# A change to a kernel

A Trainium2 kernel in Tile. Each change is traced through the code before it is run; then its result is given, and at the end why.

## The inputs

From the reference program:

~~~python
D_MODEL = 1024
BATCH = 1
SEQ = 1024
DEPTH = 1
EPS = 1e-6
CONV_WIDTH = 4
N_BRANCHES = 3
GMLP_WIDTH = D_MODEL
GMLP_GROUPS = 8
GMLP_GROUP_DIM = GMLP_WIDTH // GMLP_GROUPS
GMLP_CHUNK = 128
LRU_WIDTH = D_MODEL
LRU_HEADS = 8
LRU_HEAD_DIM = LRU_WIDTH // LRU_HEADS
LRU_C = 8.0
SSD_WIDTH = D_MODEL
SSD_HEAD_DIM = 64
SSD_HEADS = SSD_WIDTH // SSD_HEAD_DIM
SSD_GROUPS = 4
SSD_HEADS_PER_GROUP = SSD_HEADS // SSD_GROUPS
SSD_STATE = 128
SSD_CHUNK = 128
SSD_CONV_DIM = SSD_WIDTH + 2 * SSD_GROUPS * SSD_STATE
MLP_HIDDEN = 4 * D_MODEL
GMLP_IN = 2 * GMLP_WIDTH
LRU_IN = 2 * LRU_WIDTH
SSD_IN = SSD_WIDTH + SSD_CONV_DIM + SSD_HEADS
GATE_IN = N_BRANCHES * D_MODEL
D_IN = GMLP_IN + LRU_IN + SSD_IN + GATE_IN
SPLIT_POINTS = (GMLP_IN,
                GMLP_IN + LRU_IN,
                GMLP_IN + LRU_IN + SSD_WIDTH,
                GMLP_IN + LRU_IN + SSD_WIDTH + SSD_CONV_DIM,
                GMLP_IN + LRU_IN + SSD_IN)
~~~

The reference program's inputs, by name, type and shape:

~~~text
x: float32 [1, 1024, 1024]
norm_mix_g: float32 [1, 1024]
w_in: float32 [1, 1024, 10256]
b_gate: float32 [1, 3, 1024]
gmlp_ln_g: float32 [1, 1024]
gmlp_ln_b: float32 [1, 1024]
gmlp_w_s: float32 [1, 8, 128, 128]
gmlp_b_s: float32 [1, 8, 128]
lru_conv_w: float32 [1, 4, 1024]
lru_conv_b: float32 [1, 1024]
lru_w_r: float32 [1, 8, 128, 128]
lru_b_r: float32 [1, 1024]
lru_w_i: float32 [1, 8, 128, 128]
lru_b_i: float32 [1, 1024]
lru_lambda: float32 [1, 1024]
ssd_conv_w: float32 [1, 4, 2048]
ssd_conv_b: float32 [1, 2048]
ssd_dt_bias: float32 [1, 16]
ssd_a_log: float32 [1, 16]
ssd_d: float32 [1, 16]
ssd_norm_g: float32 [1, 1024]
w_branch_a: float32 [1, 1024, 1024]
w_branch_b: float32 [1, 1024, 1024]
w_branch_c: float32 [1, 1024, 1024]
w_out: float32 [1, 1024, 1024]
norm_mlp_g: float32 [1, 1024]
w_mlp_up: float32 [1, 1024, 4096]
w_mlp_down: float32 [1, 4096, 1024]
final_norm_g: float32 [1024]
~~~

## The kernel

This version passes the check below. Parts that the changes do not touch are left out, as marked.

~~~python
from contextlib import ExitStack
import concourse.bass as bass
import concourse.tile as tile
from concourse import mybir
from concourse._compat import with_exitstack
from concourse.masks import make_identity
F32 = mybir.dt.float32
F32R = mybir.dt.float32r
I32 = mybir.dt.int32
AF = mybir.ActivationFunctionType
ALU = mybir.AluOpType
ENG = mybir.EngineType
IN_ORDER = {ENG.PE, ENG.Activation}
P = 128
T = 1024
D = 1024
KD = D // P
NCH = T // P
HF = 512
EPS = 1e-6
GELU_C = 0.044715
GELU_S = 0.7978845608028654
C_U, C_V, C_XB, C_GATE, C_Z, C_XBC, C_DT, C_G = 0, 1024, 2048, 3072, 4096, 5120, 7168, 7184
VBLOCKS = ((678, 346, False), (0, 340, True), (340, 338, False))
SPACER = 32
WARM = 18
AHEAD = 2
@with_exitstack
def trunk_kernel(ctx: ExitStack, tc: tile.TileContext, x, norm_mix_g, w_in, b_gate, gmlp_ln_g, gmlp_ln_b,
# ... lines 30 to 36 left out
    base = ctx.enter_context(tc.tile_pool(name="base", bufs=1))
    wp = ctx.enter_context(tc.tile_pool(name="w", bufs=6))
    rawp = ctx.enter_context(tc.tile_pool(name="raw", bufs=2))
    small = ctx.enter_context(tc.tile_pool(name="small", bufs=1))
    auxp = ctx.enter_context(tc.tile_pool(name="auxps", bufs=4, space=bass.MemoryType.PSUM))
    wide = ExitStack()
    first = ExitStack()
    rowsp = first.enter_context(tc.tile_pool(name="rowsps", bufs=4, space=bass.MemoryType.PSUM))
    dram = ctx.enter_context(tc.tile_pool(name="scratch", bufs=1, space=bass.MemoryType.DRAM))
    normed = ExitStack()
    xp = normed.enter_context(tc.tile_pool(name="xn", bufs=16, side="right"))
    acts = ExitStack()
    pools = [acts.enter_context(tc.tile_pool(name="act", bufs=15))]
    mixers, vectors = ExitStack(), ExitStack()
    halfp = mixers.enter_context(tc.tile_pool(name="half", bufs=16))
    lrup = vectors.enter_context(tc.tile_pool(name="lruw", bufs=1))
    const = vectors.enter_context(tc.tile_pool(name="const", bufs=1))
    uid = [0]
    def nm(s):
        uid[0] += 1
        return f"{s}_{uid[0]}"
    def act(shape=(P, T), dt=F32):
        return pools[0].tile(list(shape), dt, tag="act", name=nm("a"))
    def half_(shape=(P, HF), dt=F32):
        return halfp.tile(list(shape), dt, tag="half", name=nm("h"))
    def aux():
        return auxp.tile([P, HF], F32, tag="aux", name=nm("aux"))
    def sm(n, tag, dt=F32, bufs=None):
        return small.tile([P, n], dt, tag=tag, name=nm(tag), bufs=bufs)
    sm(SPACER, "spacer")
    tt = nc.vector.tensor_tensor
    stt = nc.vector.scalar_tensor_tensor
    ts = nc.vector.tensor_scalar
    actv = nc.scalar.activation
    mm = nc.tensor.matmul
    def hsl(h):
        return slice(h * HF, h * HF + HF)
    def v_load(bi, k2, pool):
        c0, n, has_dt = VBLOCKS[bi]
        raw = pool.tile([P, 2, HF], F32, tag="raw", name=nm("raw")) if pool else act((P, 2, HF))
        rsl = slice(k2 * 256, k2 * 256 + 256)
        nc.sync.dma_start(out=raw[:, :, :n], in_=w_in[rsl, C_V + c0:C_V + c0 + n].rearrange("(k p) e -> p k e", p=P))
        if has_dt:
            nc.sync.dma_start(out=raw[:, :, n:n + 16], in_=w_in[rsl, C_DT:C_DT + 16].rearrange("(k p) e -> p k e", p=P))
        return raw
    def rsqrt_col(dst, v, scale, e):
        nh, r, q = sm(1, "rsq_v", bufs=2), sm(1, "rsq_r", bufs=2), sm(1, "rsq_q", bufs=2)
        ts(out=r, in0=v, scalar1=scale, scalar2=e, op0=ALU.mult, op1=ALU.add)
        ts(out=nh, in0=r, scalar1=-0.5, scalar2=None, op0=ALU.mult)
        ts(out=r.bitcast(I32), in0=r.bitcast(I32), scalar1=-0.5, scalar2=float(0x5F3759DF), op0=ALU.mult, op1=ALU.add)
        for i in range(3):
            stt(out=q, in0=r, scalar=nh, in1=r, op0=ALU.mult, op1=ALU.mult)
            stt(out=(dst if i == 2 else r), in0=q, scalar=1.5, in1=r, op0=ALU.add, op1=ALU.mult)
    def rsqrt_cols(dst, v, scale, e):
        n = v.shape[-1]
        nh, r, q = (sm(4, f"rsqn_{i}")[:, :n] for i in "vrq")
        ts(out=r, in0=v, scalar1=scale, scalar2=e, op0=ALU.mult, op1=ALU.add)
        ts(out=nh, in0=r, scalar1=-0.5, scalar2=None, op0=ALU.mult)
        ts(out=r.bitcast(I32), in0=r.bitcast(I32), scalar1=-0.5, scalar2=float(0x5F3759DF), op0=ALU.mult, op1=ALU.add)
        gtt, gts = nc.gpsimd.tensor_tensor, nc.gpsimd.tensor_scalar
        for i in range(3):
            gtt(out=q, in0=r, in1=r, op=ALU.mult)
            gtt(out=q, in0=q, in1=nh, op=ALU.mult)
            gts(out=q, in0=q, scalar1=1.0, scalar2=1.5, op0=ALU.mult, op1=ALU.add)
            gtt(out=(dst if i == 2 else r), in0=q, in1=r, op=ALU.mult)
    def split(dst_hi, dst_lo, src, eng=None, cast=None):
        if cast:
            cast.tensor_copy(out=dst_hi, in_=src)
        else:
            actv(dst_hi, src, AF.Copy)
        (eng or nc.vector).tensor_tensor(out=dst_lo, in0=src, in1=dst_hi.bitcast(F32), op=ALU.subtract)
    class Pairs:
        def __init__(self, *new):
            self.t, self.new = {}, new
        def tile(self, part, half, kp):
            if (part, half, kp) not in self.t:
                self.t[part, half, kp] = self.new[half % len(self.new)]((P, 2, 4, P), F32R)
            return self.t[part, half, kp]
        def rhs(self, part, k, half):
            return self.tile(part, half, k // 2)[:, k % 2]
        def tok(self, part, k, c):
            return self.tile(part, c // 4, k // 2)[:, k % 2, c % 4]
    class Whole:
        def __init__(self, hi, lo):
            self.p = (hi, lo)
        def rhs(self, part, k, half):
            return self.p[part][k][:, hsl(half)]
    def transpose_rows(row):
        ps = [rowsp.tile([P, HF], F32, tag="rps", name=nm("rps")) for _ in range(2)]
        for k in range(KD):
            nc.tensor.transpose(out=ps[k // 4][:, k % 4 * P:(k % 4 + 1) * P], in_=row[:, k * P:(k + 1) * P], identity=ident)
        return ps
    def x_high(ps, c, q):
        for k in range(4 * q, 4 * q + 4):
            actv(X.tok(0, k, c), ps[q][:, k % 4 * P:(k % 4 + 1) * P], AF.Identity, scale=g2c[:, k:k + 1])
    def x_low(ps, c, q):
        for k in range(4 * q, 4 * q + 4):
            stt(out=X.tok(1, k, c), in0=ps[q][:, k % 4 * P:(k % 4 + 1) * P], scalar=g2c[:, k:k + 1],
                in1=X.tok(0, k, c).bitcast(F32), op0=ALU.mult, op1=ALU.subtract)
    def w_pair(in_w):
        if not in_w:
            return act((P, 2, HF), F32R), act((P, 2, HF), F32R)
        return [wp.tile([P, 2, HF], F32R, tag="w", name=nm("wb")) for _ in range(2)]
# ... lines 140 to 155 left out
    X = Pairs(lambda shape, dt_: xp.tile(list(shape), dt_, tag="xn", name=nm("xn")))
    def load_rows(rws, parts):
        r = 0
        for a in parts:
            nc.sync.dma_start(out=rws[r:r + a.shape[0], :P], in_=a)
            r += a.shape[0]
    def columns(name, rws, n, pool=const):
        ps = aux()
        nc.tensor.transpose(out=ps[:, :n], in_=rws[:n, :P], identity=ident[:n, :n])
        cols = pool.tile([P, n], F32, name=name)
        nc.vector.tensor_copy(out=cols, in_=ps[:, :n])
        return cols
    def rows_of(a):
        return a.rearrange("(n p) -> n p", p=P)
# ... lines 170 to 173 left out
        stt(out=na, in0=v, scalar=-1.0, in1=v, op0=ALU.mult, op1=ALU.min)
        actv(na, na, AF.Exp)
        ts(out=z, in0=na, scalar1=2.0, scalar2=None, op0=ALU.add)
        nc.vector.reciprocal(out=z, in_=z)
        tt(out=z, in0=na, in1=z, op=ALU.mult)
        tt(out=z2, in0=z, in1=z, op=ALU.mult)
        ts(out=p, in0=z2, scalar1=2.0 / 17, scalar2=2.0 / 15, op0=ALU.mult, op1=ALU.add)
# ... lines 181 to 183 left out
        tt(out=p, in0=p, in1=z, op=ALU.mult)
        stt(out=dst, in0=v, scalar=0.0, in1=p, op0=ALU.max, op1=ALU.add)
    def gelu2(dst, ps, w):
        sq = act()[:, :w]
        actv(sq, ps, AF.Square)
        stt(out=sq, in0=sq, scalar=1.0 / GELU_C, in1=ps, op0=ALU.add, op1=ALU.mult)
        actv(sq, sq, AF.Tanh, scale=GELU_S * GELU_C)
        stt(out=dst, in0=sq, scalar=1.0, in1=ps, op0=ALU.add, op1=ALU.mult)
    dtb = const.tile([P, 16], F32, name="dtb")
    al = const.tile([P, 16], F32, name="al")
    dtr = const.tile([P, NCH, 16], F32, name="dtr")
    dcol = const.tile([P, 8], F32, name="dcol")
    bs = const.tile([P, 8, P], F32, name="bs")
    wT = const.tile([P, 8, P], F32, name="wT")
    acs = const.tile([P, P], F32, name="acs")
    nacs = const.tile([P, P], F32, name="nacs")
    v2 = [None] * NCH
    v_raw = [[None] * 4 for _ in VBLOCKS]
    def v_matmuls(bi, wk, c, ps, ks):
        c0, n, has_dt = VBLOCKS[bi]
        nt = n + (16 if has_dt else 0)
        for k in ks:
            for i, (a, w) in enumerate(((0, 0), (0, 1), (1, 0))):
                mm(ps[:, :nt], X.tok(a, k, c), wk[k][w], start=(k == 0 and i == 0), stop=(k == KD - 1 and i == 2))
    def v_chunk(bi, wk, c):
        c0, n, has_dt = VBLOCKS[bi]
        nt = n + (16 if has_dt else 0)
        ps = aux()
        v_matmuls(bi, wk, c, ps, range(KD))
        gelu2(v2[c][:, c0:c0 + n], ps[:, :n], n)
        if has_dt:
            tt(out=dtr[:, c, :], in0=ps[:, n:nt], in1=dtb, op=ALU.add)
    def v_block(bi, wk):
        for c in range(NCH):
            v_chunk(bi, wk, c)
    def gelu_in(c):
        c0, n, _ = VBLOCKS[0]
        ps, sq = v_ps[c], act()[:, :n]
        actv(sq, ps[:, :n], AF.Square)
        stt(out=sq, in0=sq, scalar=1.0 / GELU_C, in1=ps[:, :n], op0=ALU.add, op1=ALU.mult)
        return sq
    def gelu_out(c, sq):
        c0, n, _ = VBLOCKS[0]
        actv(sq, sq, AF.Tanh, scale=GELU_S * GELU_C)
        stt(out=v2[c][:, c0:c0 + n], in0=sq, scalar=1.0, in1=v_ps[c][:, :n], op0=ALU.add, op1=ALU.mult)
    with tc.manual_schedule():
        rows, v_ps, xt = [], [None] * NCH, [None] * NCH
        def row_load(c):
            rows.append(act())
            nc.sync.dma_start(out=rows[c], in_=x[c * P:(c + 1) * P, :])
# ... lines 234 to 244 left out
        ident = base.tile([P, P], F32, name="ident")
        make_identity(nc, ident)
        ones = base.tile([P, P], F32, name="ones")
        nc.vector.memset(ones, 1.0)
        tri = const.tile([P, P], F32, name="tri")
        nc.gpsimd.affine_select(out=tri, in_=ones, pattern=[[1, P]], compare_op=ALU.is_ge, fill=0.0,
                                base=0, channel_multiplier=-1)
        g2c = base.tile([P, 2 * KD], F32, name="g2c")
        eps4 = base.tile([P, 1], F32, name="eps4")
# ... lines 254 to 256 left out
        def row_sum(c):
            actv(v2[NCH - 1], rows[c], AF.Square, accum_out=ss[:, c:c + 1])
        def row_root(a, b):
            (rsqrt_cols if a else rsqrt_col)(rs[:, a:b], ss[:, a:b], 1.0 / D, EPS)
        def row_scale(c, pool=False):
            if pool:
                nc.gpsimd.tensor_scalar(out=rows[c], in0=rows[c], scalar1=rs[:, c:c + 1], scalar2=0.0, op0=ALU.mult, op1=ALU.add)
            else:
                ts(out=rows[c], in0=rows[c], scalar1=rs[:, c:c + 1], scalar2=None, op0=ALU.mult)
        def v_start(c, ks):
            if ks[0] == 0:
                v_ps[c] = aux()
            v_matmuls(0, wv0, c, v_ps[c], ks)
# ... lines 270 to 351 left out
    mainp = wide.enter_context(tc.tile_pool(name="mainps", bufs=2, space=bass.MemoryType.PSUM))
    va = columns("va", acs, P, base)
    BG, LNG, LNB, LCB, LBR, LBI, LAM, SNG, SCB, LCW = 0, 24, 32, 40, 48, 56, 64, 72, 80, 96
    vb = columns("vb", nacs, 64)
    vh = base.tile([P, P], F32, name="vh")
    ts(out=vh, in0=va, scalar1=0.5, scalar2=None, op0=ALU.mult)
    scw = const.tile([P, 64], F32, name="scw")
    ts(out=scw, in0=vb, scalar1=0.5, scalar2=None, op0=ALU.mult)
    nlam = const.tile([P, 8], F32, name="nlam")
    ts(out=nlam, in0=va[:, LAM:LAM + 8], scalar1=-1.0, scalar2=None, op0=ALU.mult)
    spl = const.tile([P, 8], F32, name="spl")
    softplus(spl, nlam)
    s1 = const.tile([P, 8], F32, name="s1")
    ts(out=s1, in0=spl, scalar1=-2.0, scalar2=None, op0=ALU.mult)
    s2 = const.tile([P, 8], F32, name="s2")
    ts(out=s2, in0=spl, scalar1=-4.0, scalar2=None, op0=ALU.mult)
    wps = [aux() for _ in range(2)]
    for i in range(8):
# ... lines 370 to 375 left out
    for q in range(2):
# ... lines 377 to 379 left out
        for i in range(4):
            g = q * 4 + i
            stt(out=bs[:, g, :], in0=ps[:, i * P:(i + 1) * P], scalar=vh[:, LNB + g:LNB + g + 1], in1=bs[:, g, :], op0=ALU.mult, op1=ALU.add)
    wv2 = v_weights(2)
    v_block(1, wv1)
    sub = ALU.subtract
    def w4(shape=(P, T), dt=F32):
        return wp.tile(list(shape), dt, tag="w", name=nm("wt"))
    def r4(shape=(P, T), dt=F32):
        return rawp.tile(list(shape), dt, tag="raw", name=nm("rt"))
    def seventh(ps, lhs, rhs, new):
        n = 0
        for kk in range(4):
            for l, r in ((0, 0), (0, 1), (1, 0)):
                mm(ps, lhs[l][kk], rhs[r][kk], start=(new and n == 0), stop=(n == 11), skip_group_check=not new)
                n += 1
    class Weights:
        def __init__(self, src, col, new):
            self.new = new
            self.a, self.b = r4((P, KD, P)), act((P, KD, P))
            for t, c0 in ((self.a, col), (self.b, col + P)):
                nc.sync.dma_start(out=t, in_=src[:, c0:c0 + P].rearrange("(k p) e -> p k e", p=P))
            self.op = {}
        def both(self, names, t):
            hi, lo = self.new((P, KD, P), F32R), self.new((P, KD, P), F32R)
            split(hi, lo, t)
            for i, n in enumerate(names):
                self.op[n] = [[p[:, 4 * i + kk, :] for kk in range(4)] for p in (hi, lo)]
        def cast1(self):
            self.both(("A11", "A12"), self.a)
        def sums1(self):
            self.s12, self.s34 = act((P, KD, P)), act((P, KD, P))
            tt(out=self.s12[:, 0:4], in0=self.b[:, 0:4], in1=self.b[:, 4:8], op=ALU.add)
            tt(out=self.s34[:, 0:4], in0=self.a[:, 0:4], in1=self.b[:, 0:4], op=sub)
        def sums2(self):
            tt(out=self.s12[:, 4:8], in0=self.s12[:, 0:4], in1=self.a[:, 0:4], op=sub)
            tt(out=self.s34[:, 4:8], in0=self.a[:, 4:8], in1=self.s12[:, 4:8], op=sub)
        def cast12(self):
            self.both(("S1", "S2"), self.s12)
        def cast34(self):
            self.both(("S3", "S4"), self.s34)
        def cast22(self):
            t = act((P, KD, P), F32R)
            split(t[:, 0:4], t[:, 4:8], self.b[:, 4:8])
            self.op["A22"] = [[t[:, 4 * p + kk, :] for kk in range(4)] for p in range(2)]
    def wtile(src):
        raw = rawp.tile([P, KD, P], F32, tag="raw", name=nm("raw"))
        nc.sync.dma_start(out=raw, in_=src.rearrange("(k p) e -> p k e", p=P))
        hi = wp.tile([P, KD, P], F32R, tag="w", name=nm("wh"))
        lo = wp.tile([P, KD, P], F32R, tag="w", name=nm("wl"))
        actv(hi, raw, AF.Copy)
        actv(lo, hi.bitcast(F32), AF.Copy, scale=-1.0)
        nc.gpsimd.dma_start(out=lo, in_=raw, accum_op=ALU.add)
        return hi, lo
    queue, ready, pending = [], [], []
    def unit(src, a, post):
        queue.append((src, a, post))
    def later(gen):
        pending.append(gen)
    def step():
        for g_ in list(pending):
            try:
                next(g_)
            except StopIteration:
                pending.remove(g_)
    def ahead(n):
        while len(ready) < min(n, len(queue)):
            ready.append(wtile(queue[len(ready)][0]))
    def product(ps, w, a, halves=(0, 1)):
        n = 0
        for k in range(KD):
            for wi, ai in ((0, 0), (0, 1), (1, 0)):
                for h in halves:
                    mm(ps[:, hsl(h)], w[wi][:, k, :], a.rhs(ai, k, h), start=(n == 0), stop=(n == 3 * KD - 1))
                n += 1
    def one_unit():
        ahead(AHEAD + 1)
        src, a, post = queue.pop(0)
        w = ready.pop(0)
        ps = mainp.tile([P, T], F32, tag="ps", name=nm("ps"))
        product(ps, w, a)
        post(ps)
        step()
    def run():
        while queue:
            one_unit()
    def unit_in(col, post):
        unit(w_in[:, col:col + P], X, post)
    def conv(dst, ps, taps, bias):
        actv(dst, ps, AF.Identity, scale=taps[3], bias=bias)
        for j in (1, 2, 3):
            stt(out=dst[:, j:], in0=ps[:, :T - j], scalar=taps[3 - j], in1=dst[:, j:], op0=ALU.mult, op1=ALU.add)
    yd = {b: dram.tile([KD, P, T], F32, name=f"y{b}_d") for b in "abc"}
    gd = [dram.tile([KD, P, T], F32, name=f"g{b}_d") for b in range(3)]
    yr_d = dram.tile([KD, P, T], F32, name="yr_d")
    hr_d = dram.tile([KD, P, T], F32, name="hr_d")
    dt = const.tile([P, NCH, 16], F32, name="dt")
    na = const.tile([P, 16], F32, name="na")
    adt = const.tile([P, NCH, 16], F32, name="adt")
    etot = const.tile([P, P], F32, name="etot")
    w2 = const.tile([P, NCH, 16], F32, name="w2")
    acs_d = dram.tile([2, P, P], F32, name="acs_d")
    acs_v = acs_d.rearrange("t (c h) l -> t c h l", h=16)
    def dt_stages():
        softplus(dt.rearrange("p c h -> p (c h)"), dtr.rearrange("p c h -> p (c h)"))
        tc.keep_in_program_order(actv(na, al, AF.Exp))
        ts(out=adt, in0=dt, scalar1=-1.0, scalar2=None, op0=ALU.mult)
        tt(out=adt, in0=adt, in1=na.unsqueeze(1).to_broadcast([P, NCH, 16]), op=ALU.mult)
        yield
        adt_f = adt.rearrange("p c h -> p (c h)")
        ps_a = aux()
        mm(ps_a[:, :P], tri, adt_f, start=True, stop=True)
        mm(ps_a[:, P:2 * P], ones, adt_f, start=True, stop=True)
        nc.vector.tensor_copy(out=acs, in_=ps_a[:, :P])
        actv(etot, ps_a[:, P:2 * P], AF.Exp)
        w2f = w2.rearrange("p c h -> p (c h)")
        tt(out=w2f, in0=ps_a[:, P:2 * P], in1=acs, op=ALU.subtract)
        actv(w2f, w2f, AF.Exp)
        tt(out=w2f, in0=w2f, in1=dt.rearrange("p c h -> p (c h)"), op=ALU.mult)
        yield
        ps_t = aux()
        nc.tensor.transpose(out=ps_t[:, :P], in_=acs, identity=ident)
        acsT = act((P, 2, P))
        nc.vector.tensor_copy(out=acsT[:, 0, :], in_=ps_t[:, :P])
        actv(acsT[:, 1, :], ps_t[:, :P], AF.Exp)
        nc.gpsimd.dma_start(out=acs_d.rearrange("t r l -> r t l"), in_=acsT)
        yield
    decays = dt_stages()
    next(decays)
    later(decays)
    def ssd_units(g):
        S = {}
        def xbc(key, ct):
            def post(ps):
                c = act()
                conv(c, ps, [scw[:, j * 16 + ct:j * 16 + ct + 1] for j in range(4)], vh[:, SCB + ct:SCB + ct + 1])
                t = act()
                actv(t, c, AF.Tanh)
                stt(out=c, in0=t, scalar=1.0, in1=c, op0=ALU.add, op1=ALU.mult)
                S[key] = c
                if key == "x1":
                    later(ssd_stages(g, S))
            unit_in(C_XBC + ct * P, post)
        xbc("b", 8 + g)
        xbc("c", 12 + g)
        xbc("x0", 2 * g)
        xbc("x1", 2 * g + 1)
    def ssd_stages(g, S):
# ... lines 528 to 531 left out
        def tok(c):
            return slice(c * P, (c + 1) * P)
        def rows_in(half):
            for q in (2 * half, 2 * half + 1):
                e = E[q] = act((P, 2, 4, P))
                for cc in range(2):
                    nc.gpsimd.dma_start(out=e[:, cc], in_=acs_v[0, 2 * q + cc, hs, :].partition_broadcast(P))
        def s1_(half):
# ... lines 540 to 563 left out
            for q in (2 * half, 2 * half + 1):
                e = E[q]
                for cc in range(2):
                    for h in range(4):
                        col = (2 * q + cc) * 16 + 4 * g + h
                        actv(e[:, cc, h, :], e[:, cc, h, :], AF.Relu, scale=-1.0, bias=acs[:, col:col + 1])
                actv(e, e, AF.Exp, scale=-1.0)
                for cc in range(2):
                    i = (2 * q + cc) % 4
                    tt(out=e[:, cc], in0=e[:, cc], in1=cbm[:, i].unsqueeze(1).to_broadcast([P, 4, P]), op=ALU.mult)
        def s2_(half):
            for q in (2 * half, 2 * half + 1):
# ... lines 576 to 581 left out
                for cc in range(2):
# ... lines 583 to 588 left out
                    for h in range(4):
                        col = c * 16 + 4 * g + h
                        o = slice(h * 64, h * 64 + 64)
                        stt(out=dst[:, o], in0=pv[q][:, cc, o], scalar=etot[:, col:col + 1],
                            in1=st[:, cc * 256 + h * 64:cc * 256 + h * 64 + 64], op0=ALU.mult, op1=ALU.add)
        def s3_(half):
            tk = hsl(half)
            for j in range(2):
# ... lines 597 to 606 left out
                tt(out=y, in0=yi, in1=y, op=ALU.add)
                stt(out=y, in0=Xf[j][:, tk], scalar=dcol[:, 2 * g + j:2 * g + j + 1], in1=y, op0=ALU.mult, op1=ALU.add)
                nc.gpsimd.dma_start(out=yr_d[2 * g + j][:, tk], in_=y)
        rows_in(0)
        yield
        s1_(0)
        yield
        s2_(0)
        yield
        s3_(0)
        rows_in(1)
        yield
        s1_(1)
        yield
        s2_(1)
        yield
        s3_(1)
    PLAIN = 6
    def lru_units(h):
        S = {}
        def post_x(ps):
            xb = S["xb"] = act()
            conv(xb, ps, [va[:, LCW + j * 8 + h:LCW + j * 8 + h + 1] for j in range(4)], va[:, LCB + h:LCB + h + 1])
            wraw = lrup.tile([P, 256], F32, tag="lr", name=nm("lr"))
            tc.keep_in_program_order(nc.sync.dma_start(out=wraw[:, :P], in_=lru_w_r[0, h]))
            tc.keep_in_program_order(nc.sync.dma_start(out=wraw[:, P:], in_=lru_w_i[0, h]))
            S["w"] = [lrup.tile([P, 256], F32R, tag=f"lw{i}", name=nm("lw")) for i in range(2)]
            split(S["w"][0], S["w"][1], wraw)
            S["xs"] = []
            for half in range(2):
                p_ = half_(dt=F32R), half_(dt=F32R)
                split(p_[0], p_[1], xb[:, hsl(half)])
                S["xs"].append(p_)
            if h < PLAIN:
                later(stages(False))
            elif h == 7:
                v_group(0)
        def post_g(ps):
            S["g2"] = act()
            gelu2(S["g2"], ps, T)
            later(stages(True))
        def stages(gated):
            if not gated:
                yield
            xb, w = S["xb"], S["w"]
            y = act()
            for half in range(2):
                tk = hsl(half)
                tri_ = []
                for q in range(2):
                    ps = aux()
                    for n, (wi, ai) in enumerate(((0, 0), (0, 1), (1, 0))):
                        mm(ps, w[wi][:, q * P:(q + 1) * P], S["xs"][half][ai], start=(n == 0), stop=(n == 2))
                    t = half_()
                    o = (LBR, LBI)[q] + h
                    actv(t, ps, AF.Tanh, scale=0.5, bias=vh[:, o:o + 1])
                    tri_.append(t)
                tr, ti = tri_
                m = half_()
                actv(m, tr, AF.Exp, scale=s2[:, h:h + 1], bias=s2[:, h:h + 1])
                actv(tr, tr, AF.Tanh, scale=s1[:, h:h + 1], bias=s1[:, h:h + 1])
                stt(out=m, in0=m, scalar=1.0, in1=tr, op0=ALU.add, op1=ALU.mult)
                stt(out=tr, in0=m, scalar=2.0, in1=m, op0=ALU.add, op1=ALU.mult)
                nc.gpsimd.tensor_scalar(out=m, in0=m, scalar1=1.0, scalar2=1.0, op0=ALU.mult, op1=ALU.add)
                actv(tr, tr, AF.Sqrt, scale=-1.0 / 16)
                stt(out=ti, in0=ti, scalar=1.0, in1=xb[:, tk], op0=ALU.add, op1=ALU.mult)
                nc.gpsimd.tensor_tensor(out=ti, in0=ti, in1=tr, op=ALU.mult)
                nc.vector.tensor_tensor_scan(out=y[:, tk], data0=m, data1=ti, initial=(0.0 if half == 0 else y[:, HF - 1:HF]),
                                             op0=ALU.mult, op1=ALU.add)
            if gated:
                nc.gpsimd.tensor_tensor(out=S["g2"], in0=y, in1=S["g2"], op=ALU.mult)
                nc.gpsimd.dma_start(out=yd["b"][h], in_=S["g2"])
            else:
                nc.gpsimd.dma_start(out=hr_d[h], in_=y)
        unit_in(C_XB + h * P, post_x)
        if h >= PLAIN:
            unit_in(C_GATE + h * P, post_g)
    v_of = {}
    def v_group(g):
        if g < 8:
            v_of[g] = act((P, NCH, P))
            nc.gpsimd.dma_start(out=v_of[g], in_=vn_d[:, g * P:(g + 1) * P].rearrange("(c p) d -> p c d", p=P))
    def gmlp_unit(g):
        def stages(u2):
            if g == 0:
                later(x_forms())
            elif g == 5:
                later(first_pair())
            yield
            vg = v_of.pop(g)
            y = act()
            for half in range(2):
                ps = aux()
                for i in range(4):
                    mm(ps[:, i * P:(i + 1) * P], vg[:, half * 4 + i, :], wT[:, g, :], start=True, stop=True)
                stt(out=y[:, hsl(half)].rearrange("p (c t) -> p c t", t=P), in0=ps.rearrange("p (c t) -> p c t", t=P),
                    scalar=vh[:, LNG + g:LNG + g + 1], in1=bs[:, g, :].unsqueeze(1).to_broadcast([P, 4, P]), op0=ALU.mult, op1=ALU.add)
            nc.gpsimd.tensor_tensor(out=y, in0=y, in1=u2, op=ALU.mult)
            nc.gpsimd.dma_start(out=yd["a"][g], in_=y)
        def post(ps):
            u2 = act()
            gelu2(u2, ps, T)
            later(stages(u2))
            v_group(g + 1)
        unit_in(C_U + g * P, post)
    XF = {n: [[X.rhs(part, 4 * kh + kk, th) for kk in range(4)] for part in range(2)]
          for n, kh, th in (("B11", 0, 0), ("B21", 1, 0), ("B22", 1, 1), ("T3", 0, 1))}
    def x_forms():
# ... lines 715 to 717 left out
        for kp in range(2):
            def quarter(part, kh, th):
                return X.tile(part, th, 2 * kh + kp).bitcast(F32)
            def in_halves(name, t):
                for kk in range(2):
                    pr = half_((P, 4, P), F32R), half_((P, 4, P), F32R)
                    for part in range(2):
                        XF[name][part][2 * kp + kk] = pr[part]
                    split(pr[0], pr[1], t[:, kk])
# ... lines 727 to 730 left out
            tt(out=t3, in0=t3, in1=e, op=ALU.add)
            yield
            tt(out=d, in0=quarter(0, 0, 0), in1=t3, op=ALU.add)
            tt(out=d, in0=quarter(1, 0, 0), in1=d, op=ALU.add)
            in_halves("T2", d)
            yield
            tt(out=e, in0=quarter(0, 1, 1), in1=d, op=sub)
            tt(out=e, in0=quarter(1, 1, 1), in1=e, op=ALU.add)
            in_halves("T1", e)
            yield
            tt(out=d, in0=quarter(0, 1, 0), in1=d, op=sub)
            tt(out=d, in0=quarter(1, 1, 0), in1=d, op=ALU.add)
            pr = act((P, 2, 4, P), F32R), act((P, 2, 4, P), F32R)
            split(pr[0], pr[1], d)
            for part in range(2):
                for kk in range(2):
                    XF["T4"][part][2 * kp + kk] = pr[part][:, kk]
            yield
        assert not queue
        for kp in range(2):
            split(X.tile(0, 1, kp), X.tile(1, 1, kp), third[kp])
    actx_pool = []
    two = (P, 2, HF)
    def actx():
        return actx_pool[0].tile(list(two), F32, tag="actx", name=nm("x"))
    class Pair:
        def __init__(self, kind, br, e):
            self.kind, self.br, self.e, self.o, self.y = kind, br, e, {}, {}
            self.w = Weights(w_in, {"t": C_G + br * D, "z": C_Z, "g": C_GATE}[kind] + e * P, w4)
        def mul(self, ps, left, right, new):
            seventh(ps, self.w.op[left], XF[right], new)
        def gate(self, half, b, src=None):
            o = self.o[half][:, b]
            if self.kind == "t":
                col = BG + self.br * 8 + self.e + b
                actv(o, o if src is None else src, AF.Tanh, scale=0.5, bias=vh[:, col:col + 1])
            elif src is not None:
                actv(o, src, AF.Copy)
        def part(self, d, half):
            return d[self.e:self.e + 2, :, hsl(half)].rearrange("e p t -> p e t")
        def rows(self, half):
            if self.kind != "t":
                self.y[half] = actx()
                nc.sync.dma_start(out=self.y[half], in_=self.part({"z": yr_d, "g": hr_d}[self.kind], half))
        def done(self, half):
            if self.kind == "t":
                nc.gpsimd.dma_start(out=self.part(gd[self.br], half), in_=self.o[half])
            else:
                later({"z": self.post_z, "g": self.post_g}[self.kind](half))
        def post_g(self, half):
            o, y, t = self.o[half], self.y[half], actx()
            actv(t, o, AF.Square)
            stt(out=t, in0=t, scalar=1.0 / GELU_C, in1=o, op0=ALU.add, op1=ALU.mult)
            actv(t, t, AF.Tanh, scale=GELU_S * GELU_C)
            yield
            stt(out=o, in0=t, scalar=1.0, in1=o, op0=ALU.add, op1=ALU.mult)
            tt(out=o, in0=o, in1=y, op=ALU.mult)
            nc.gpsimd.dma_start(out=self.part(yd["b"], half), in_=o)
        def post_z(self, half):
            o, y, t = self.o[half], self.y[half], actx()
            actv(t, o, AF.Tanh, scale=0.5)
            stt(out=o, in0=t, scalar=1.0, in1=o, op0=ALU.add, op1=ALU.mult)
            tt(out=o, in0=o, in1=y, op=ALU.mult)
            actv(t, o, AF.Square)
            yield
            tt(out=t[:, 0], in0=t[:, 0], in1=t[:, 1], op=ALU.add)
            yield
            yield
            vs = aux()
            mm(vs, ones, t[:, 0], start=True, stop=True)
            r, q = y[:, 0], y[:, 1]
            actv(r, vs, AF.Sqrt, scale=1.0 / 256, bias=eps4)
            nc.vector.reciprocal(out=r, in_=r)
            tt(out=q, in0=r, in1=r, op=ALU.mult)
            stt(out=q, in0=vs, scalar=256 * 4.0 * EPS, in1=q, op0=ALU.add, op1=ALU.mult)
            ts(out=q, in0=q, scalar1=-0.5 / 256, scalar2=1.5, op0=ALU.mult, op1=ALU.add)
            tt(out=r, in0=r, in1=q, op=ALU.mult)
            for b in range(2):
                col = SNG + self.e + b
                stt(out=o[:, b], in0=o[:, b], scalar=va[:, col:col + 1], in1=r, op0=ALU.mult, op1=ALU.mult)
            nc.gpsimd.dma_start(out=self.part(yd["c"], half), in_=o)
        def p1(self):
            self.b1 = gps.tile([P, HF], F32, tag="gps", name=nm("gps"))
            self.mul(self.b1, "A11", "B11", True)
            self.o[0] = act(two)
            actv(self.o[0][:, 0], self.b1, AF.Copy)
        def p2(self):
            b0 = gps.tile([P, HF], F32, tag="gps", name=nm("gps"))
            self.mul(b0, "A12", "B21", True)
            tt(out=self.o[0][:, 0], in0=b0, in1=self.o[0][:, 0], op=ALU.add)
        def p5(self):
            self.b2 = aux()
            self.mul(self.b2, "S1", "T1", True)
            self.o[1] = act(two)
            actv(self.o[1][:, 1], self.b2, AF.Copy)
            self.gate(0, 0)
            self.rows(1)
        def p6(self):
            self.mul(self.b1, "S2", "T2", False)
            actv(self.o[1][:, 0], self.b1, AF.Copy)
        def p3(self):
            self.mul(self.b2, "S4", "B22", False)
            tt(out=self.o[1][:, 0], in0=self.b2, in1=self.o[1][:, 0], op=ALU.add)
        def p7(self):
            self.mul(self.b1, "S3", "T3", False)
            tt(out=self.o[1][:, 1], in0=self.b1, in1=self.o[1][:, 1], op=ALU.add)
            for b in range(2):
                self.gate(1, b)
            self.done(1)
            self.rows(0)
        def p4(self):
            self.mul(self.b1, "A22", "T4", False)
            self.gate(0, 1, self.b1)
            self.done(0)
    pairs = [(br, e) for br in (2, 1, 0) for e in range(0, KD, 2)]
    pairs = [("t",) + p_ for p_ in pairs]
    for i in range(3):
        pairs.insert(5 * i + 1, ("z", 0, 2 * i))
        pairs.insert(5 * i + 3, ("g", 0, 2 * i))
    pairs.insert(15, ("z", 0, 6))
    cur = []
    def first_pair():
        z = Pair(*pairs.pop(0))
        cur.append(z)
        yield
        z.w.cast1()
        z.w.sums1()
        z.w.sums2()
        yield
        z.w.cast12()
    for r, heads in enumerate(((0, 1), (2, 3), (4,), (5, 6, 7))):
        ssd_units(r)
        for h in heads:
            lru_units(h)
    for g in range(8):
        gmlp_unit(g)
    ahead(AHEAD)
    v_block(2, wv2)
    vn_d = dram.tile([T, D], F32, name="vn_d")
    for c in range(NCH):
        st = sm(12, "bst")
        for i in range(2):
            nc.vector.bn_stats(out=st[:, 6 * i:6 * i + 6], in_=v2[c][:, hsl(i)])
        mv = sm(2, "bmv")
        nc.vector.bn_aggr(out=mv, in_=st.rearrange("p (a b) -> p a b", b=6))
        rs = sm(1, "lrs")
        rsqrt_col(rs, mv[:, 1:2], 1.0, 4.0 * EPS)
        ts(out=v2[c], in0=v2[c], scalar1=mv[:, 0:1], scalar2=rs, op0=ALU.subtract, op1=ALU.mult)
        nc.gpsimd.dma_start(out=vn_d[c * P:(c + 1) * P, :], in_=v2[c])
    run()
    while pending:
        step()
    wide.close()
    gatep = ExitStack()
    gps = gatep.enter_context(tc.tile_pool(name="gateps", bufs=4, space=bass.MemoryType.PSUM, reuse_waits="tile"))
    late, more = [], []
    def act3(shape=(P, T), dt=F32):
        return late[0].tile(list(shape), dt, tag="act3", name=nm("b"))
    def act1(shape=(P, T), dt=F32):
        return more[0].tile(list(shape), dt, tag="act1", name=nm("c"))
    BRANCHES = (("c", 2, w_branch_c), ("b", 1, w_branch_b), ("a", 0, w_branch_a))
    ORDER = (("A12", "B21"), ("A11", "B11"), ("S1", "T1"), ("S4", "B22"), ("S2", "T2"), ("S3", "T3"), ("A22", "T4"))
    NM = len(BRANCHES) * len(ORDER)
    L, R, OP, gate_in, merged, prior, mps, defer = {}, {}, {}, {}, {}, {}, {}, {}
    last = []
    M = Pairs(act3)
    def w_view(b, name, h):
        eh, kh = int(name[1]) - 1, int(name[2]) - 1
        r0 = kh * HF + 256 * h
        return BRANCHES[b][2][0][r0:r0 + 256, hsl(eh)].rearrange("(k p) e -> p k e", p=P)
    def y_view(b, name, h):
        kh, th = int(name[1]) - 1, int(name[2]) - 1
        return yd[BRANCHES[b][0]][4 * kh + 2 * h:4 * kh + 2 * h + 2, :, hsl(th)].rearrange("k p t -> p k t")
    def w_load(b, name, new, key=None):
        L[b, key or name] = [new(two) for _ in range(2)]
        for h, t in enumerate(L[b, key or name]):
            nc.sync.dma_start(out=t, in_=w_view(b, name, h))
    def y_load(b, name):
        R[b, name] = [act1(two) for _ in range(2)]
        for h, t in enumerate(R[b, name]):
            nc.sync.dma_start(out=t, in_=y_view(b, name, h))
    def y_first(b, new):
        R[b, "first"] = [new(two, F32R) for _ in range(2)]
        for h, t in enumerate(R[b, "first"]):
            nc.sync.dma_start(out=t.bitcast(F32), in_=y_view(b, "B21", h))
    def gate_load(b, eh, th):
        for j in range(2):
            t = gate_in[b, eh, th, j] = act(two)
            e = 4 * eh + 2 * j
            nc.scalar.dma_start(out=t, in_=gd[BRANCHES[b][1]][e:e + 2, :, hsl(th)].rearrange("e p t -> p e t"))
    def add_into(out_, in_):
        nc.gpsimd.dma_start(out=out_, in_=in_, accum_op=ALU.add)
    def sums_load(b):
        w_load(b, "A21", w4, "S")
        for h in range(2):
            add_into(L[b, "S"][h], w_view(b, "A22", h))
    def op_new(b, i, side):
        if b == 0 and i == 0:
            return act
        if i == 0:
            return act3 if side == 0 else act1
        if b == 2:
            return {(2, 1): act, (4, 1): act, (5, 1): act1, (6, 0): act, (6, 1): act1}.get((i, side), act3)
        return act3
    def make(b, i, s):
# ... lines 936 to 938 left out
        if side == 0:
# ... lines 940 to 942 left out
            if i == 2:
                actv(src, src, AF.Copy, scale=-1.0)
                add_into(src, L[b, "A11"][h])
                for k in range(2 * h):
# ... lines 947 to 993 left out
    def to_operand(q, j, t):
        eh, th = q
        tv = t.rearrange("p k (c l) -> p k c l", c=4)
        h_, l_ = M.tile(0, th, 2 * eh + j), M.tile(1, th, 2 * eh + j)
        actv(h_, tv, AF.Copy, scale=0.5)
        stt(out=l_, in0=tv, scalar=0.5, in1=h_.bitcast(F32), op0=ALU.mult, op1=ALU.subtract)
    def finish(b, r, q, j, t):
        if b == 0:
# ... lines 1002 to 1018 left out
    def collect(b, r, p, ps):
# ... lines 1020 to 1025 left out
        q, of = {1: ((0, 0), 0), 4: ((0, 1), 3), 5: ((1, 1), 2), 6: ((1, 0), None)}[r]
        g = gate_in[b, q[0], q[1], j]
        if of is None:
            stt(out=g[:, s], in0=g[:, s], scalar=1.0, in1=ps, op0=ALU.add, op1=ALU.mult)
        else:
            t = prior[b, of, j]
            tt(out=t[:, s], in0=ps, in1=t[:, s], op=ALU.add)
            if s == 1:
                stt(out=g, in0=g, scalar=1.0, in1=t, op0=ALU.add, op1=ALU.mult)
        if s == 1:
            finish(b, r, q, j, g)
# ... lines 1037 to 1050 left out
        if b == 2 and r == 6 and p < 3:
            wo_make(0, p)
        d = defer.pop((n, p), None)
        if d:
            d()
        collect(b, r, p, ps)
    wo, wo_raw = [[], []], {}
    def wo_load(nb, k2):
        t = wo_raw[nb, k2] = r4(two)
        nc.sync.dma_start(out=t, in_=w_out[k2 * 256:k2 * 256 + 256, hsl(nb)].rearrange("(k p) e -> p k e", p=P))
    def wo_make(nb, k2):
        hi, lo = w_pair(nb == 0 and k2 < 3)
        split(hi, lo, wo_raw.pop((nb, k2)))
        wo[nb] += [(hi[:, k, :], lo[:, k, :]) for k in range(2)]
        if nb * 4 + k2 + 2 < 8:
            wo_load(*divmod(nb * 4 + k2 + 2, 4))
    vectors.close()
    gx = ExitStack()
    actx_pool.append(gx.enter_context(tc.tile_pool(name="actx", bufs=4, reuse_waits="tile")))
    z, prev = cur.pop(), None
    with tc.manual_schedule():
        z.w.cast22()
        while z:
            nxt = Pair(*pairs.pop(0)) if pairs else None
            z.p1()
            z.w.cast34()
            step()
            if prev:
                prev.p4()
                step()
            z.p2()
            if nxt:
                nxt.w.cast1()
            else:
                w_load(0, "A12", r4)
                y_first(0, act)
                w_load(0, "A11", w4)
            step()
            z.p5()
            if nxt:
                nxt.w.sums1()
            else:
                make(0, 0, 2)
            step()
            z.p6()
            if nxt:
                nxt.w.sums2()
                nxt.w.cast12()
            else:
                sums_load(0)
                make(0, 0, 3)
            step()
            z.p3()
            if nxt:
                nxt.w.cast22()
            else:
                make(0, 0, 0)
            step()
            z.p7()
            if not nxt:
                make(0, 0, 1)
            step()
            prev, z = z, nxt
    assert not pending
# ... lines 1115 to 1119 left out
    more.append(mixers.enter_context(tc.tile_pool(name="act1", bufs=12, reuse_waits="tile")))
    normed.close()
    late.append(ctx.enter_context(tc.tile_pool(name="act3", bufs=16, side="right", reuse_waits="tile")))
# ... lines 1123 to 1129 left out
    aux2p = ctx.enter_context(tc.tile_pool(name="aux2ps", bufs=4, space=bass.MemoryType.PSUM, reuse_waits="tile"))
    def aux2():
        return aux2p.tile([P, HF], F32, tag="aux2", name=nm("aux2"))
# ... lines 1133 to 1142 left out
    pools[0] = ctx.enter_context(tc.tile_pool(name="act2", bufs=27, reuse_waits="tile"))
    skipped = [act() for _ in range(25)]
    H = []
    def residual(c):
        h = act()
        nc.scalar.dma_start(out=h, in_=x[c * P:(c + 1) * P, :])
        H.append(h)
# ... lines 1150 to 1152 left out
    NF = w_up.shape[1] // P
    NS = NF // 2
    h_d = dram.tile([NCH, P, D], F32, name="h_d")
    FORMS = ("A11", "A12", "A22", "S1", "S2", "S3", "S4")
    u_d = dram.tile([len(FORMS), NS, P, HF], F32, name="u_d")
    def out_products(ps, nb, c, ks):
        for k in ks:
            for a, w in ((0, 0), (0, 1), (1, 0)):
                mm(ps, M.tok(a, k, c), wo[nb][k][w], start=(k == 0 and a + w == 0), stop=(k == KD - 1 and a == 1))
# ... lines 1162 to 1182 left out
    def row_rms(row, junk):
        ssum = sm(1, "ssum", bufs=2)
        actv(junk, row, AF.Square, accum_out=ssum)
        rs = sm(1, "rs", bufs=2)
        rsqrt_col(rs, ssum, 1.0 / D, EPS)
        return rs
    def norm_scale(row):
        xn = act()
        rs = row_rms(row, xn)
        actv(xn, row, AF.Identity, scale=rs)
        return xn
    def transpose_plain(xn, c):
        th = c // 4
        for q in range(2):
            ps = aux()
            for i in range(4):
                k = q * 4 + i
                nc.tensor.transpose(out=ps[:, i * P:(i + 1) * P], in_=xn[:, k * P:(k + 1) * P], identity=ident)
            for i in range(4):
                k = q * 4 + i
                if (th, k // 2) not in Nf:
                    Nf[th, k // 2] = act((P, 2, HF))
                actv(Nf[th, k // 2][:, k % 2, (c % 4) * P:(c % 4 + 1) * P], ps[:, i * P:(i + 1) * P], AF.Identity, scale=g2c[:, KD + k:KD + k + 1])
    forms = {}
    def form(name, ts_, new):
        pr = []
        for t in ts_:
            hi, lo = new((P, 2, HF), F32R), new((P, 2, HF), F32R)
            split(hi, lo, t)
            pr.append((hi, lo))
        forms[name] = [[pr[kk // 2][part][:, kk % 2, :] for kk in range(4)] for part in range(2)]
    def quad(th, kh):
        return [Nf[th, 2 * kh], Nf[th, 2 * kh + 1]]
    def square_relu(c):
        actv(c, c, AF.Relu)
        actv(c, c, AF.Square)
    class Super:
        def __init__(self, s, w):
            self.s, self.w = s, w
        def mul(self, ps, left, right, new):
            seventh(ps, self.w.op[left], forms[right], new)
        def store(self, names, t):
            i = FORMS.index(names[0])
            if len(names) == 1:
                nc.gpsimd.dma_start(out=u_d[i, self.s], in_=t)
            else:
                nc.gpsimd.dma_start(out=u_d[i:i + 2, self.s].rearrange("f p t -> p f t"), in_=t.rearrange("p (f t) -> p f t", f=2))
        def p1(self):
            self.b1 = aux2()
            self.mul(self.b1, "A11", "B11", True)
            self.o0 = act()
            actv(self.o0[:, hsl(0)], self.b1, AF.Copy)
        def p2(self, square=True):
            b0 = aux()
            self.mul(b0, "A12", "B21", True)
            c = self.o0[:, hsl(0)]
            tt(out=c, in0=b0, in1=c, op=ALU.add)
            if square:
                self.square_first()
        def square_first(self):
            c = self.o0[:, hsl(0)]
            square_relu(c)
            self.store(("A11",), c)
        def p5(self):
            self.b2 = aux()
            self.mul(self.b2, "S1", "T1", True)
            self.o1 = act()
            actv(self.o1[:, hsl(1)], self.b2, AF.Copy)
        def p6(self):
            self.mul(self.b1, "S2", "T2", False)
            actv(self.o0[:, hsl(1)], self.b1, AF.Copy)
        def p3(self):
            self.mul(self.b2, "S4", "B22", False)
            c = self.o0[:, hsl(1)]
            tt(out=c, in0=self.b2, in1=c, op=ALU.add)
            square_relu(c)
        def p7(self):
            self.mul(self.b1, "S3", "T3", False)
            c = self.o1[:, hsl(1)]
            tt(out=c, in0=self.b1, in1=c, op=ALU.add)
            square_relu(c)
        def sums(self):
            self.s12, self.s34 = act(), act()
            a11, a21, a22 = self.o0[:, hsl(0)], self.o0[:, hsl(1)], self.o1[:, hsl(1)]
            tt(out=self.s34[:, hsl(0)], in0=a11, in1=a21, op=sub)
            tt(out=self.s12[:, hsl(0)], in0=a21, in1=a22, op=ALU.add)
            tt(out=self.s12[:, hsl(1)], in0=self.s12[:, hsl(0)], in1=a11, op=sub)
            self.store(("S1", "S2"), self.s12)
        def p4(self):
            self.mul(self.b1, "A22", "T4", False)
            c = self.o1[:, hsl(0)]
            actv(c, self.b1, AF.Relu)
            actv(c, c, AF.Square)
        def last_sum(self):
            tt(out=self.s34[:, hsl(1)], in0=self.o1[:, hsl(0)], in1=self.s12[:, hsl(1)], op=sub)
            self.store(("A12", "A22"), self.o1)
            self.store(("S3", "S4"), self.s34)
    NJ = NF // KD
    BURSTS = (("S1", "T1"), ("S4", "B22"), ("A12", "B21"), ("A11", "B11"), ("S2", "T2"), ("S3", "T3"), ("A22", "T4"))
    NB = NJ * len(BURSTS)
    W2, U2, OPS = {}, {}, {}
    def dn_weights(j, name, new):
        if j == NJ:
            return
        kh, nb = int(name[1]) - 1, int(name[2]) - 1
        src = w_dn[j * D:(j + 1) * D, hsl(nb)].rearrange("(k h p) e -> h p k e", h=2, p=P)[kh]
        W2[j, name] = [new((P, 2, HF)) for _ in range(2)]
        for i, t in enumerate(W2[j, name]):
            nc.sync.dma_start(out=t, in_=src[:, 2 * i:2 * i + 2])
    def dn_rows(n, new):
        if n >= NB:
            return
        j, i = divmod(n, 7)
        f = FORMS.index(BURSTS[i][0])
        U2[n] = [new((P, 2, HF)) for _ in range(2)]
        for h, t in enumerate(U2[n]):
            nc.sync.dma_start(out=t, in_=u_d[f, 4 * j + 2 * h:4 * j + 2 * h + 2].rearrange("s p t -> p s t"))
    def dn_prepare(n):
        j, i = divmod(n, 7)
        left, right = BURSTS[i]
        B = lambda name: W2[j, name]
# ... lines 1304 to 1309 left out
        for h in range(2):
# ... lines 1311 to 1319 left out
            elif right == "B11":
                tt(out=B("B12")[h], in0=B("B22")[h], in1=B("B12")[h], op=sub)
            yield
        if right == "B11":
            dn_weights(j + 1, "B22", r4)
# ... lines 1325 to 1329 left out
        for h in range(2):
# ... lines 1331 to 1333 left out
            if h == 1:
                OPS[n] = [[[pr[kk // 2][part][:, kk % 2, :] for kk in range(4)] for part in range(2)] for pr in (u, w)]
                dn_rows(n + 2, w4)
            yield
    def dn_steps():
        for n in range(NB):
            yield from dn_prepare(n)
    main = {}
    def dn_product(n, p):
# ... lines 1343 to 1356 left out
        tt(out=h, in0=ps, in1=h, op=ALU.add)
        return c, nb
    def advance(gen):
        next(gen, None)
    def plain_weights():
        pr = []
        for b in range(2):
            t = r4((P, KD, P))
            nc.sync.dma_start(out=t, in_=w_up[:, b * P:(b + 1) * P].rearrange("(k p) e -> p k e", p=P))
            hi, lo = w4((P, KD, P), F32R), w4((P, KD, P), F32R)
            pr.append((t, hi, lo))
        return pr
    def plain(z, b, half, w):
        ps = (aux2 if half == 0 else aux)()
        n = 0
        for k in range(KD):
            f = forms[f"B{k // 4 + 1}{half + 1}"]
            for l, r in ((0, 0), (0, 1), (1, 0)):
                mm(ps, w[1 + l][:, k, :], f[r][k % 4], start=(n == 0), stop=(n == 3 * KD - 1))
                n += 1
        o = (z.o0, z.o1)[b][:, hsl(half)]
        actv(o, ps, AF.Relu)
        return o
    with tc.manual_schedule():
# ... lines 1381 to 1419 left out
        for j in range(2):
            tt(out=T1[j], in0=n12[j], in1=n11[j], op=sub)
        z1.p2(False)
        form("T1", T1, act3)
        for j in range(2):
# ... lines 1425 to 1454 left out
        for s in range(2, NS):
# ... lines 1456 to 1467 left out
            if last:
                advance(dn)
            z.p2()
            if nxt:
                nxt.cast1()
# ... lines 1473 to 1502 left out
        H = [None] * NCH
# ... lines 1504 to 1512 left out
        def out_row(c, nb, o):
            nc.sync.dma_start(out=out[c * P:(c + 1) * P, hsl(nb)], in_=o)
        def row_scale(c):
            rs = roots[:, c:c + 1]
            tt(out=sums[c, 0], in0=sums[c, 0], in1=sums[c, 1], op=ALU.add)
            rsqrt_col(rs, sums[c, 0], 1.0 / D, EPS)
            return rs
        def last_rows(c, rs, left):
            o = scaled[c]
            left(o[:, hsl(0)], rs)
            out_row(c, 0, o[:, hsl(0)])
            actv(o[:, hsl(1)], o[:, hsl(1)], AF.Identity, scale=rs)
            out_row(c, 1, o[:, hsl(1)])
        def by_scalar(o, rs):
            actv(o, o, AF.Identity, scale=rs)
        def by_vector(o, rs):
            ts(out=o, in0=o, scalar1=rs, scalar2=None, op0=ALU.mult)
        waiting = None
# ... lines 1531 to 1562 left out
_INS = ['x', 'norm_mix_g', 'w_in', 'b_gate', 'gmlp_ln_g', 'gmlp_ln_b', 'gmlp_w_s', 'gmlp_b_s', 'lru_conv_w',
# ... lines 1564 to 1566 left out
_OUTS = [((1, 1024, 1024), 'float32')]
def kernel(**inputs):
# ... lines 1569 to 1575 left out
    for name in _INS:
        a = _np.ascontiguousarray(inputs[name])
        arrays[f"in_{name}_dram"] = a
        args.append(nc.dram_tensor(f"in_{name}_dram", a.shape, _mybir.dt.from_np(a.dtype), kind="ExternalInput").ap())
    for i, (shape, dtype) in enumerate(_OUTS):
        dt = _mybir.dt.from_np(_np.dtype(dtype))
        args.append(nc.dram_tensor(f"out_{i}_dram", shape, dt, kind="ExternalOutput").ap())
# ... lines 1583 to 1587 left out
~~~

## The check

Each version is built for the chip and then run in the instruction-level simulator with its race detector on. The run must end, and the outputs must be finite and agree with the reference within bounds. A version can fail by a data race, a semaphore race, a deadlock, NaN or inf, wrong values, a read of memory that it has not written, or a refusal by the build. The simulator fills memory that was never written with NaN and refuses most reads of bytes that still belong to an earlier tile. Tile gives a tile its slot at its first write; tiles of one tag take their slots in the order in which the code first writes them, while other ready work may be reordered; a deadlock over slots is found when the kernel is built. The race detector takes semaphore waits and drains, with what follows from them, as order. Queue order serves between TensorE's matmuls and transposes, except in the row-tile case below; on another engine it does not order a compute instruction's write after an earlier compute instruction's read, whatever the distance. It also counts as data races, when nothing orders them, two engines on one PSUM bank and 32-partition quadrant, reads included; two matmuls from different row tiles of one tiling mode into one bank and quadrant; and two Pool instructions in which different Q7 cores both read or both write the same 16 partitions, the cores being counted from each operand's start partition. A wait on an engine's compute instruction covers its earlier compute instructions. Most reads of SBUF or PSUM bytes last written under another tensor's name are refused, padding included.

## Change 1, to the kernel above

~~~diff
--- before.py
+++ after.py
@@ -784,12 +784,17 @@
             actv(t, t, AF.Tanh, scale=GELU_S * GELU_C)
             yield
             stt(out=o, in0=t, scalar=1.0, in1=o, op0=ALU.add, op1=ALU.mult)
+            yield
             tt(out=o, in0=o, in1=y, op=ALU.mult)
             nc.gpsimd.dma_start(out=self.part(yd["b"], half), in_=o)
         def post_z(self, half):
             o, y, t = self.o[half], self.y[half], actx()
+            if half == 0:
+                for _ in range(4):
+                    yield
             actv(t, o, AF.Tanh, scale=0.5)
             stt(out=o, in0=t, scalar=1.0, in1=o, op0=ALU.add, op1=ALU.mult)
+            yield
             tt(out=o, in0=o, in1=y, op=ALU.mult)
             actv(t, o, AF.Square)
             yield
@@ -798,13 +803,17 @@
             yield
             vs = aux()
             mm(vs, ones, t[:, 0], start=True, stop=True)
-            r, q = y[:, 0], y[:, 1]
-            actv(r, vs, AF.Sqrt, scale=1.0 / 256, bias=eps4)
-            nc.vector.reciprocal(out=r, in_=r)
-            tt(out=q, in0=r, in1=r, op=ALU.mult)
-            stt(out=q, in0=vs, scalar=256 * 4.0 * EPS, in1=q, op0=ALU.add, op1=ALU.mult)
-            ts(out=q, in0=q, scalar1=-0.5 / 256, scalar2=1.5, op0=ALU.mult, op1=ALU.add)
-            tt(out=r, in0=r, in1=q, op=ALU.mult)
+            yield
+            r, nh, q = y[:, 0], y[:, 1], t[:, 1]
+            ts(out=r, in0=vs, scalar1=1.0 / 256, scalar2=4.0 * EPS, op0=ALU.mult, op1=ALU.add)
+            ts(out=nh, in0=r, scalar1=-0.5, scalar2=None, op0=ALU.mult)
+            ts(out=r.bitcast(I32), in0=r.bitcast(I32), scalar1=-0.5, scalar2=float(0x5F3759DF), op0=ALU.mult, op1=ALU.add)
+            for _ in range(3):
+                yield
+                tt(out=q, in0=r, in1=r, op=ALU.mult)
+                tt(out=q, in0=q, in1=nh, op=ALU.mult)
+                stt(out=r, in0=q, scalar=1.5, in1=r, op0=ALU.add, op1=ALU.mult)
+            yield
             for b in range(2):
                 col = SNG + self.e + b
                 stt(out=o[:, b], in0=o[:, b], scalar=va[:, col:col + 1], in1=r, op0=ALU.mult, op1=ALU.mult)
@@ -858,7 +867,7 @@
         z.w.sums2()
         yield
         z.w.cast12()
-    for r, heads in enumerate(((0, 1), (2, 3), (4,), (5, 6, 7))):
+    for r, heads in enumerate(((0, 1), (2, 3), (4, 5), (6, 7))):
         ssd_units(r)
         for h in heads:
             lru_units(h)
@@ -1075,10 +1084,10 @@
             z.p1()
             z.w.cast34()
             step()
+            z.p2()
             if prev:
+                step()
                 prev.p4()
-                step()
-            z.p2()
             if nxt:
                 nxt.w.cast1()
             else:
~~~

### Trace

1. Hunks, in the diff's order.
 - `post_g`: one `yield` between the two last vector operations. Touches `o`, `y` lifetimes.
 - `post_z`, head: four yields for `half == 0`, and one after the first `stt`. Touches the lifetimes of `y`, `t` (tag `actx`, `bufs=4`) and `o` (tag `act`).
 - `post_z`, root: `Sqrt` plus reciprocal becomes a bit-pattern start and three Newton rounds on `y[:, 0]`, `y[:, 1]`, `t[:, 1]`, with yields. `vs` (tag `aux`, PSUM) is live over one yield.
 - Head lists: `(4, 5), (6, 7)` for `(4,), (5, 6, 7)`.
 - Pair loop: `z.p2()` moves ahead of the step and `prev.p4()`. Touches tag `gps`, `bufs=4`.

2. Root arithmetic. `r` becomes vs/256 + 4·EPS and `nh` is -r/2. The integer line is the same expression as in `rsqrt_col`. Each round takes q = r·r, then q·nh, then (q + 1.5)·r, which is Newton's step for 1/sqrt. The old code aimed at the same quantity. `t[:, 1]` was consumed by `tt(out=t[:, 0], in0=t[:, 0], in1=t[:, 1], op=ALU.add)` and the matmul reads only `t[:, 0]`, so `q` overwrites dead data already written under the same name. `y` was last needed by `tt(out=o, in0=o, in1=y, op=ALU.mult)`. `ts(out=r, in0=vs, ...)` has one PSUM input, and the other operands are in SBUF. The values are sound.

3. `gps` slots. Does `p2` before `prev.p4` need a fifth bank? Live at `p2` are prev's `b1`, z's `b1` and z's `b0`: three of four. Even in rotation, allocations run b1, b0, b1, b0, b1; the fifth follows the `p4` that last reads the first. This closes. `b0` and `b1` are different tiles, and two live tiles never share a bank.

4. `aux` slots. `b2` lives from `p5` to `p3`; `vs` lives from its matmul to the `ts` one step later. At most a few of four are live.

5. Head lists. Gated heads are `h >= PLAIN`, that is 6 and 7, in both versions. `elif h == 7: v_group(0)` still runs before `gmlp_unit(0)`. The total of units is unchanged, and only where head 5 stands against `ssd_units(3)` moves. `S` is per call, so no key crosses. Parts of `s1_`, `s2_`, `s3_` are left out, so their pool counts cannot be formed here.

6. Step numbering in the pair loop. With `prev` set there are seven steps per iteration: s1 after `cast34`, s2 after `p2`, then `prev.p4()`, s3 after `cast1`, s4 after `p5`, s5 after `p6`, s6 after `p3`, s7 after `p7`. `done(1)` falls in `p7`, so its generator first runs at s7 of its own iteration i. `done(0)` falls in `p4`, between s2 and s3 of i+1, so its generator first runs at s3 of i+1.

7. Calls of the new `post_z`. For half 1:
 - call 1: tanh and `stt`; 2: product and Square; 3: sum; 4: nothing; 5: matmul into `vs`; 6: the three `ts`; 7, 8, 9: Newton rounds; 10: scaling and DMA.
 - Call 1 is s7 of i, so call 9 is s1 of i+2 and call 10 is s2 of i+2.

 Half 0 has four empty calls first, s3 to s6 of i+1. Tanh, the first write of `t`, is call 5 at s7 of i+1. Square is s1 of i+2, the sum s2, the matmul s4, the `ts` lines s5, round 1 s6, round 2 s7 of i+2, round 3 s1 of i+3, scaling s2 of i+3.

8. The pair order. After the insertions the list is t, z, t, g, t, t, z, t, g, t, t, z, t, g, t, z, t, t, t. The z pairs stand at 1, 6, 11, 15 and the g pairs at 3, 8, 13. A g pair follows a z pair at a distance of two.

9. `actx` tiles with z at i = 1 and g at 3.
 - z `y[1]`: written in `p5` of 1, last read at s2 of 3.
 - z `t` of half 1: s7 of 1 to s1 of 3.
 - z `y[0]`: `rows(0)` in `p7` of 1 to s2 of 4, as `in1=r` of the scaling.
 - z `t` of half 0: s7 of 2 to s1 of 4, as `q` of round 3.

 In iteration 2 exactly four are live, which fits.

 Iteration 3: by s2 both half-1 tiles are finished, leaving two live. `p5` calls `self.rows(1)` and g `y[1]` makes three. `p7` calls `self.done(1)` and then `self.rows(0)`, so g `y[0]` makes four. Then s7 runs z's half-0 call 12 (round 2) and afterwards `post_g(1)`, whose `actv(t, o, AF.Square)` first writes a fifth tile.

10. Can that fifth tile get a slot? The four holders are z `y[0]`, z `t`, g `y[1]`, g `y[0]`. The g tiles are read only after the Square. z `t` still has round 3 at s1 of 4 (`tt(out=q, in0=r, in1=r, ...)`), and z `y[0]` has that round and the scaling at s2 of 4. Both stand later in the code than the Square.

 Between them on VectorE is `stt(out=t, in0=t, scalar=1.0 / GELU_C, in1=o, ...)` of `post_g`, which reads the Square's result. VectorE would therefore wait on the Square, the Square on a slot, and the slot on round 3 behind that `stt`. The Trainium skill on memories says that VectorE and ScalarE queues are strict FIFO, so nothing overtakes once issued.

11. Is the written order kept? The loop stands under `with tc.manual_schedule():`, while code outside it asks for `tc.keep_in_program_order(...)` on single instructions; that points to written order inside the block. If ready VectorE work could be lifted, round 3, which needs only VectorE and tiles already held, could go ahead and free z `t`. This is the one escape.

12. The old code against the constant 4. Half 0 ran from the step after `p4` in i+1 and ended three calls later in that same iteration, so z held no `actx` tile when g at i+2 began. The constant agreed with that. The new yields carry two tiles into i+3. The same overlap recurs at 6/8 and 11/13.

13. `act` tiles. z's `o[0]` also lives to s2 of i+3, adding pressure on 15 slots; parts of `x_forms` are left out, so that total is not formed.

14. Weighing. Arithmetic, `gps`, `aux` and names close. The `actx` count is five live tiles against four slots at s7 of iteration 3, with the releases behind an instruction that waits for the slot. The expected result is a cycle over slots, found when the kernel is built; only reordering inside the manual block would avoid it.

Verdict before the run: it deadlocks (chance of passing: 13 in 100).

### Result

The version deadlocked.

~~~text
DeadlockException: Deadlock detected!
Tile x_880_6002 (needed by I-6003, InstActivation from kernel.py::782) is waiting for a slot of tag 'actx' of pool 'actx' (bufs=4); all of that tag's slots are held by x_841_5709, x_852_5771, x_872_5935, x_879_5997.
If the tiles on a line above must be live at the same time, raise bufs= for their tag or give some of them another tag.
  line 1592, in kernel: with _tile.TileContext(nc) as tc:
~~~

## Trying a fix

Steps 9 and 10 found it: x_880, `post_g`'s `t` (I-6003), is the fifth `actx` tile; x_841 and x_852 are z's `y[0]` and `t`, x_872 and x_879 g's rows. Round 3 must precede that Square; one empty call fewer does it without more SBUF.

~~~diff
--- before.py
+++ after.py
@@ -791,5 +791,5 @@
             o, y, t = self.o[half], self.y[half], actx()
             if half == 0:
-                for _ in range(4):
+                for _ in range(3):
                     yield
             actv(t, o, AF.Tanh, scale=0.5)
~~~

Half 0 now writes `t` at s6 of i+1, with four tiles live, and runs round 3 at s7 of i+2. Its generator is older in `pending`, so it precedes `post_g(1)` and frees `t`; `y[0]` and three g tiles make exactly four. Scaling moves to s1 of i+3. In iteration 3 the counted `act` tiles peak near 13 of 15. A fault in left-out lines, hidden by the early stop, remains the risk. Chance of passing: 86 in 100.

The patched version passed the check.

The pass confirms the count: with round 3 at s7, ahead of `post_g`'s Square, four slots suffice, and likewise for the z and g pairs at 6/8 and 11/13, which share the line. The patch cures the fault by writing half 0's work one step earlier; it adds no explicit dependency. It gives up one of four empty calls for half 0. The single hunks of the change were not tested alone, and the patched version was not run on a chip.

## Why change 1 failed

The rule comes from the message: four slots, all held, and a fifth tile's first write can go ahead only when a holder's last use can come before it. Here those last uses were written after the waiting Square, on a queue that reached them only after work that reads it. Before the change z's half 0 took four calls, s2 to s5 of i+1, so its two tiles were free before the g pair's `rows(1)` in iteration i+2.

On a chip. The build stops while the instructions are being ordered, so no program exists and nothing reaches a chip.

The trace in hindsight. Steps 9 and 10 decided it, and the run of the patched version bears out their count: moving round 3 one step earlier was enough. The message places the first write of x_880 at line 782, the Square of `post_g`; which tiles the four holders are follows from the count, not from the message.

Step 11 left open whether written order holds inside `manual_schedule`; the deadlock settles that no reordering rescued round 3. Steps 5 and 13 left sums open because of omitted lines; the pass shows that the patched version has no second fault there for the check to find.

To carry over. When yields are added to generators that a step loop advances, recount at which step each tile is first written and last read, and compare the tiles live together with `bufs`, across the next user of the tag too. Reusing a tile as scratch late in such a generator lengthens its life by every yield in between.
